# A change to a kernel

A Trainium2 kernel in Tile. Each change is traced through the code before it is run; then its result is given, and at the end why.

## The inputs

From the reference program:

~~~python
D_MODEL = 2048
BATCH = 1
SEQ = 256
DEPTH = 2
W_CONV = D_MODEL // 2
HEAD_DIM = 64
N_Q_HEADS = (D_MODEL // 2) // HEAD_DIM
N_KV_HEADS = N_Q_HEADS // 4
GQA_GROUP = N_Q_HEADS // N_KV_HEADS
W_ATT = N_Q_HEADS * HEAD_DIM
W_KV = N_KV_HEADS * HEAD_DIM
W_MIX = W_CONV + W_ATT
IN_SPLITS = [W_CONV, W_CONV, W_CONV, W_ATT, W_KV, W_KV, W_ATT]
W_IN = sum(IN_SPLITS)
CONV_WIDTH = 31
CONV_PAD = CONV_WIDTH // 2
WINDOW = 128
BLK = 128
NUM_BUCKETS = 32
MAX_DISTANCE = 128
PLE_DIM = 256
EPS = 1e-6
NEG = -1e30
N_MIXERS = 2
BLOCK = 128
NEG_INF = -1e30
RMS_EPS = 1e-6
FOX_HEAD_DIM = 64
FOX_HEADS = D_MODEL // FOX_HEAD_DIM
FOX_WIDTH = FOX_HEADS * FOX_HEAD_DIM
FOX_IN = 4 * FOX_WIDTH + FOX_HEADS
SWA_HEAD_DIM = 64
SWA_Q_HEADS = D_MODEL // SWA_HEAD_DIM
SWA_KV_HEADS = SWA_Q_HEADS // 8
SWA_GROUP = SWA_Q_HEADS // SWA_KV_HEADS
SWA_WINDOW = 128
SWA_WIDTH = SWA_Q_HEADS * SWA_HEAD_DIM
SWA_KV_WIDTH = SWA_KV_HEADS * SWA_HEAD_DIM
ROPE_THETA = 500000.0
def setup_inputs(seed=0):
    out = dict(first_inputs(seed))
    for name, value in second_inputs(seed + 1).items():
        if name != "x":
            out[name + "_2"] = value
    return out
def setup_inputs(seed=0):
    import zlib
    import numpy as np
    out = dict(_drawn_inputs(seed))
    spreads = {}
    factors = {'norm_g': 5.873,
     'conv_b': 4.519,
     'cln_g': 7.49,
     'cln_b': 8.0,
     'sink': 8.0,
     'pe_g': 4.456,
     'norm_g_2': 6.484,
     'swa_sinks_2': 35.066,
     'final_g_2': 7.501}
    for name, (base, spread) in spreads.items():
        noise = np.random.default_rng([zlib.crc32(name.encode()), seed]).standard_normal(out[name].shape)
        drawn = base * np.exp(spread * noise) if base else spread * noise
        out[name] = __import__('jax').numpy.asarray(drawn.astype(out[name].dtype))
    for name, factor in factors.items():
        out[name] = (out[name] * factor).astype(out[name].dtype)
    return out
~~~

## The kernel

This version passes the check below.

~~~python
from contextlib import ExitStack
import numpy as np
import concourse.bass as bass
import concourse.tile as tile
from concourse import mybir
from concourse._compat import with_exitstack
from concourse.masks import make_identity
F32 = mybir.dt.float32
F32R = mybir.dt.float32r
AF = mybir.ActivationFunctionType
ALU = mybir.AluOpType
PSUM = bass.MemoryType.PSUM
DRAM = bass.MemoryType.DRAM
P = 128
T = 256
D = 2048
KC = D // P
NP = KC // 2
EPS = 1e-6
NEG = -1e30
TAPS = 31
PAD = TAPS // 2
AW = T + 2 * PAD
ROPE_HALF = 8
ROPE_THETA = 500000.0
CONV_PER_TICK = 4
WAIT_P, WAIT_V = 4, 2
@with_exitstack
def block_kernel(ctx: ExitStack, tc: tile.TileContext, I, out):
    nc = tc.nc
    V, A, G, PE = nc.vector, nc.scalar, nc.gpsimd, nc.tensor
    def pool(name, bufs, **kw):
        return ctx.enter_context(tc.tile_pool(name=name, bufs=bufs, **kw))
    cp = pool("const", 1)
    hp = pool("state", 1)
    opp = pool("operand", 1)
    wp = pool("weights", 1)
    ap_ = pool("attn", 1)
    sp = pool("small", 2)
    pp = pool("psum", 1, space=PSUM)
    dp = pool("dram", 1, space=DRAM)
    def work(name, shape=(P, 2, T)):
        return ap_.tile(list(shape), F32, tag=name, bufs=3 if name == "t" else 2, name=name)
    def mm_bank():
        return pp.tile([P, 2, T], F32, tag="mm", bufs=2, name="mm")
    def s_bank():
        return pp.tile([P, 2, T], F32, tag="s", bufs=2, name="s")
    def pt_bank():
        return pp.tile([P, 2, T], F32, tag="pt", bufs=2, name="pt")
    def o_bank():
        return pp.tile([P, 2, T], F32, tag="o", bufs=1, name="o")
    def cv_bank():
        return pp.tile([P, 2, T], F32, tag="cv", bufs=1, name="cv")
    def op_pair():
        hi = opp.tile([P, 2, T], F32R, tag="oh", bufs=12, name="oh")
        lo = opp.tile([P, 2, T], F32R, tag="ol", bufs=12, name="ol")
        return hi, lo
    background = []
    def start(gen, delay=0):
        background.append([delay, gen])
    def tick():
        for item in list(background):
            item[0] -= 1
            while item[0] <= 0:
                try:
                    item[0] = next(item[1])
                except StopIteration:
                    background.remove(item)
                    break
    def drain(gens=None):
        while any(gens is None or item[1] in gens for item in background):
            tick()
    h = [hp.tile([P, 2, T], F32, tag=f"h{j}", name=f"h{j}") for j in range(NP)]
    vec = cp.tile([P, 8, KC], F32, name="vec")
    cvec = cp.tile([P, 3, 2, 8], F32, name="cvec")
    sinkb = cp.tile([P, 2, 16], F32, name="sinkb")
    ssinkb = cp.tile([P, 32], F32, name="ssinkb")
    nsinkb = cp.tile([P, 2, 16], F32, name="nsinkb")
    nssinkb = cp.tile([P, 32], F32, name="nssinkb")
    bf = cp.tile([32, 1], F32, name="bf")
    mask = cp.tile([P, T], F32, name="mask")
    rbx = cp.tile([33, 16], F32, name="rbx")
    selr = cp.tile([P, 32], F32, name="selr")
    sel = cp.tile([P, 32], F32R, name="sel")
    ident = cp.tile([P, P], F32, name="ident")
    ones = cp.tile([P, 2], F32, name="ones")
    onesq = cp.tile([P, P], F32, name="onesq")
    cwh = cp.tile([P, 2, 8, TAPS], F32, name="cwh")
    chalf = cp.tile([P, 3, 2, 8], F32, name="chalf")
    peh = cp.tile([P, 2, KC], F32, name="peh")
    fgn = cp.tile([P, KC], F32, name="fgn")
    bd = dp.tile([16, 512], F32, name="bd")
    bdr = dp.tile([16, P, 512], F32, name="bdr")
    def load_h(js):
        for j in js:
            nc.sync.dma_start(out=h[j], in_=I["x"][:, 2 * j:2 * j + 2, :])
    def load_consts():
        nc.sync.dma_start(out=cvec, in_=I["cvec"])
        cw = work("t", (P, 2, 8, TAPS))
        nc.sync.dma_start(out=cw, in_=I["convw"])
        V.tensor_scalar(out=cwh, in0=cw, scalar1=0.5, scalar2=None, op0=ALU.mult)
        V.tensor_scalar(out=chalf, in0=cvec, scalar1=0.5, scalar2=None, op0=ALU.mult)
    def load_more_consts():
        onehot = work("t", (33, 512))
        nc.sync.dma_start(out=onehot, in_=I["onehot"])
        nc.sync.dma_start(out=rbx[0:32, :], in_=I["rel_bias"])
        nc.sync.dma_start(out=sinkb, in_=I["sink"][None, :, :].broadcast_to([P, 2, 16]))
        nc.sync.dma_start(out=ssinkb, in_=I["swa_sinks_2"][0:1, :].broadcast_to([P, 32]))
        nc.sync.dma_start(out=bf, in_=I["bf"])
        nc.sync.dma_start(out=mask, in_=I["cmask"])
        nc.sync.dma_start(out=selr, in_=I["sel"])
        V.tensor_scalar(out=nsinkb, in0=sinkb, scalar1=-1.0, scalar2=None, op0=ALU.mult)
        V.tensor_scalar(out=nssinkb, in0=ssinkb, scalar1=-1.0, scalar2=None, op0=ALU.mult)
        V.tensor_scalar(out=peh, in0=vec[:, 2:4, :], scalar1=0.5, scalar2=None, op0=ALU.mult)
        V.tensor_tensor(out=fgn, in0=vec[:, 4, :], in1=vec[:, 5, :], op=ALU.mult)
        V.tensor_copy(out=sel, in_=selr)
        yield 2
        ps = o_bank()
        PE.matmul(out=ps[0:16].rearrange("p a t -> p (a t)"), lhsT=rbx, rhs=onehot,
                  start=True, stop=True)
        brow = work("t", (16, 512))
        V.tensor_copy(out=brow, in_=ps[0:16].rearrange("p a t -> p (a t)"))
        nc.sync.dma_start(out=bd, in_=brow)
        for g in range(4):
            yield 2
            nc.sync.dma_start(out=bdr[4 * g:4 * g + 4].rearrange("h p t -> p h t"),
                              in_=bd[None, 4 * g:4 * g + 4, :].broadcast_to([P, 4, 512]))
    def load_bias(g2):
        b = ap_.tile([P, 2, 3 * P], F32, tag="bias", bufs=2, name="bias")
        base = bdr[2 * g2:2 * g2 + 2]
        src = bass.AP(tensor=base.tensor, offset=base.offset + 127,
                      ap=[[511, P], [512 * P, 2], [1, 3 * P]])
        nc.sync.dma_start(out=b, in_=src)
        return b
    count = [0]
    early = {}
    def load_unit(src):
        raw = wp.tile([P, 1024], F32, tag="wraw", bufs=4, name="wraw")
        nc.sync.dma_start(out=raw, in_=src)
        return raw
    def unit(src, pool_every, key=None):
        raw = early.pop(key) if key in early else load_unit(src)
        hi = wp.tile([P, 1024], F32R, tag="whi", bufs=3, name="whi")
        lo = wp.tile([P, 1024], F32R, tag="wlo", bufs=3, name="wlo")
        A.copy(out=hi, in_=raw)
        count[0] += 1
        eng = G if pool_every and count[0] % pool_every == 0 else V
        eng.tensor_tensor(out=lo, in0=raw, in1=hi.bitcast(F32), op=ALU.subtract)
        return hi, lo
    def gemm_half(ps, w, chunk, a, kh, op, pool_every, first, last):
        hi, lo = unit(w[chunk, kh], pool_every, key=(w.tensor.name, w.offset, chunk, kh))
        for k in range(8):
            c = kh * 8 + k
            xh, xl = op[c // 2][0][:, c % 2, :], op[c // 2][1][:, c % 2, :]
            PE.matmul(out=ps[:, a, :], lhsT=hi[:, k * P:(k + 1) * P], rhs=xh,
                      start=(first and k == 0), stop=False)
            PE.matmul(out=ps[:, a, :], lhsT=hi[:, k * P:(k + 1) * P], rhs=xl,
                      start=False, stop=False)
        for k in range(8):
            c = kh * 8 + k
            xh = op[c // 2][0][:, c % 2, :]
            PE.matmul(out=ps[:, a, :], lhsT=lo[:, k * P:(k + 1) * P], rhs=xh,
                      start=False, stop=(last and k == 7))
        tick()
    def gemm_pair(w, pair, op, pool_every, khs=(0, 1)):
        ps = mm_bank()
        for a in range(2):
            for n, kh in enumerate(khs):
                gemm_half(ps, w, 2 * pair + a, a, kh, op, pool_every, n == 0, n == 1)
        return ps
    def gemm_two_pairs(w, pairs, op, pool_every, khs=(0, 1), before_second=None):
        ps = [mm_bank(), mm_bank()]
        order = [(0, 0, 0), (1, 0, 0), (0, 0, 1), (0, 1, 0), (0, 1, 1), (1, 0, 1), (1, 1, 0),
                 (1, 1, 1)]
        for i, (b, a, n) in enumerate(order):
            if n == 1 and before_second is not None:
                before_second()
                before_second = None
            gemm_half(ps[b], w, 2 * pairs[b] + a, a, khs[n], op, pool_every, n == 0, n == 1)
            if i == 4:
                yield ps[0]
        yield ps[1]
    def gemm_all(w, op, pool_every, khs=(0, 1), before_second=None):
        yield from gemm_two_pairs(w, (0, 1), op, pool_every, khs, before_second)
        for j in range(2, NP):
            yield gemm_pair(w, j, op, pool_every, khs)
    def gemm_tok(w, op, pool_every, second):
        pss = [mm_bank()[:, 0, :], second()[:, 0, :]]
        for u in range(4):
            hi, lo = unit(w[u], pool_every)
            for k in range(4):
                c = 4 * u + k
                for t in range(2):
                    xh = op[c // 2][0][:, c % 2, t * P:(t + 1) * P]
                    xl = op[c // 2][1][:, c % 2, t * P:(t + 1) * P]
                    wh, wl = hi[:, k * T:(k + 1) * T], lo[:, k * T:(k + 1) * T]
                    PE.matmul(out=pss[t], lhsT=xh, rhs=wh, start=(c == 0), stop=False)
                    PE.matmul(out=pss[t], lhsT=xl, rhs=wh, start=False, stop=False)
                    PE.matmul(out=pss[t], lhsT=xh, rhs=wl, start=False, stop=(c == KC - 1))
            tick()
        return pss
    def bc2(t):
        return t[:, None, :].broadcast_to([P, 2, T])
    def times_R(ps, R):
        z = work("z")
        V.tensor_tensor(out=z, in0=ps, in1=bc2(R), op=ALU.mult)
        return z
    def split_into(hi, lo, src, scale=None):
        if scale is None:
            A.copy(out=hi, in_=src)
            V.tensor_tensor(out=lo, in0=src, in1=hi.bitcast(F32), op=ALU.subtract)
        else:
            A.activation(out=hi, in_=src, func=AF.Copy, scale=scale)
            V.scalar_tensor_tensor(out=lo, in0=src, scalar=scale, in1=hi.bitcast(F32),
                                   op0=ALU.mult, op1=ALU.subtract)
    def split(src, scale=None):
        hi, lo = op_pair()
        split_into(hi, lo, src, scale)
        return hi, lo
    def scaled_split(src, gcols, on_dve=False):
        hi, lo = op_pair()
        for a in range(2):
            g = gcols[:, a:a + 1]
            if on_dve:
                V.tensor_scalar(out=hi[:, a, :], in0=src[:, a, :], scalar1=g, scalar2=None,
                                op0=ALU.mult)
            else:
                A.activation(out=hi[:, a, :], in_=src[:, a, :], func=AF.Copy, scale=g)
            V.scalar_tensor_tensor(out=lo[:, a, :], in0=src[:, a, :], scalar=g,
                                   in1=hi[:, a, :].bitcast(F32), op0=ALU.mult,
                                   op1=ALU.subtract)
        return hi, lo
    class SumSq:
        def __init__(self, tag="acc"):
            self.tag, self.acc = tag, None
        def add(self, src, gcols=None):
            first = self.acc is None
            if first:
                self.acc = ap_.tile([P, 2, T], F32, tag=self.tag, bufs=1, name="acc")
                sq = self.acc
            else:
                sq = work("t")
            if gcols is None:
                A.activation(out=sq, in_=src, func=AF.Square)
            else:
                for a in range(2):
                    A.activation(out=sq[:, a, :], in_=src[:, a, :], func=AF.Square,
                                 scale=gcols[:, a:a + 1])
            if not first:
                V.tensor_tensor(out=self.acc, in0=self.acc, in1=sq, op=ALU.add)
        def fold(self):
            V.tensor_tensor(out=self.acc[:, 0, :], in0=self.acc[:, 0, :], in1=self.acc[:, 1, :],
                            op=ALU.add)
        def add_chunk(self, src):
            sq = work("t", (P, T))
            A.activation(out=sq, in_=src, func=AF.Square)
            V.tensor_tensor(out=self.acc[:, 0, :], in0=self.acc[:, 0, :], in1=sq, op=ALU.add)
        def token_sums(self):
            ps = o_bank()
            for t in range(2):
                PE.matmul(out=ps[:, 0, 2 * t:2 * t + 2], lhsT=self.acc[:, 0, t * P:(t + 1) * P],
                          rhs=ones, start=True, stop=True)
            return ps[:, 0, 0:4:2]
    def rsqrt_small(v, n):
        y = sp.tile([P, n], F32, tag="rs_y", bufs=4, name="rs_y")
        iv, iy = v.bitcast(mybir.dt.int32), y.bitcast(mybir.dt.int32)
        V.tensor_scalar(out=iy, in0=iv, scalar1=1, scalar2=None, op0=ALU.arith_shift_right)
        V.tensor_scalar(out=iy, in0=iy, scalar1=-1, scalar2=0x5F3759DF, op0=ALU.mult, op1=ALU.add)
        for _ in range(3):
            t1 = sp.tile([P, n], F32, tag="rs_t", bufs=4, name="rs_t")
            V.tensor_tensor(out=t1, in0=y, in1=y, op=ALU.mult)
            V.scalar_tensor_tensor(out=t1, in0=t1, scalar=-0.5, in1=v, op0=ALU.mult, op1=ALU.mult)
            y2 = sp.tile([P, n], F32, tag="rs_y", bufs=4, name="rs_y")
            V.scalar_tensor_tensor(out=y2, in0=t1, scalar=1.5, in1=y, op0=ALU.add, op1=ALU.mult)
            y = y2
        return y
    def mean_eps(ps, n, extra=None):
        v = sp.tile([P, 2], F32, tag="rs_v", bufs=2, name="rs_v")
        if extra is not None:
            u = sp.tile([P, 2], F32, tag="rs_u", bufs=2, name="rs_u")
            V.tensor_tensor(out=u, in0=ps, in1=extra, op=ALU.mult)
            ps = u
        V.tensor_scalar(out=v, in0=ps, scalar1=1.0 / n, scalar2=EPS, op0=ALU.mult, op1=ALU.add)
        return v
    def to_rows(col, R):
        ps = o_bank()
        for t in range(2):
            PE.transpose(out=ps[:, 0, t * P:(t + 1) * P],
                         in_=col[:, t:t + 1].broadcast_to([P, P]), identity=ident)
        A.copy(out=R, in_=ps[:, 0, :])
    def row_tile(name):
        return ap_.tile([P, T], F32, tag="R", bufs=4, name=name)
    def norm_gen(ss, n, box, wait=(1, 2)):
        ss.fold()
        yield wait[0]
        box[0] = rsqrt_small(mean_eps(ss.token_sums(), n), 2)
        yield wait[1]
        R = row_tile("R")
        to_rows(box[0], R)
        box[1] = R
    def silu2(ps, R, name):
        z = times_R(ps, R)
        t = work("t")
        A.activation(out=t, in_=z, func=AF.Tanh, scale=0.5)
        g = work(name)
        V.scalar_tensor_tensor(out=g, in0=t, scalar=1.0, in1=z, op0=ALU.add, op1=ALU.mult)
        return g
    vv = ap_.tile([P, 3072], F32R, tag="vv", name="vv")
    vg = vv[:, 0:2560].rearrange("p (k g s d) -> p k g s d", k=2, g=4, s=5)
    vh, vl = (vv[:, 1536 * i:1536 * i + 1536].rearrange("p (k c s d) -> p k c s d", k=2, c=4, s=3)
              for i in range(2))
    kdh = ap_.tile([P, 2, 4, T], F32R, tag="kdh", name="kdh")
    kdl = ap_.tile([P, 4, T], F32R, tag="kdl", name="kdl")
    def attend_gen(q, k_of, c, mask_of, keys, gate, dst, vA=None, vB=None, shared_v=None,
                   sink=None, nsink=None, extra=None):
        sc = [s_bank(), s_bank()]
        for qt in range(2):
            n = keys[qt]
            qs = slice(qt * P, (qt + 1) * P)
            for hh in range(2):
                PE.matmul(out=sc[hh][:, qt, 0:n], lhsT=q[:, 2 * c + hh, qs],
                          rhs=k_of(hh)[0][:, 0:n], start=True, stop=False)
            for hh in range(2):
                r = slice(64 * hh, 64 * hh + 64)
                PE.matmul(out=sc[hh][:, qt, 0:n], lhsT=q[r, 2 * c + hh, qs],
                          rhs=k_of(hh)[1][:, 0:n], start=False, stop=(extra is None))
            if extra is not None:
                for hh in range(2):
                    l, r = extra(hh)
                    PE.matmul(out=sc[hh][:, qt, 0:n], lhsT=l, rhs=r[:, 0:n], start=False, stop=True)
        pr = ap_.tile([P, 2, 2, T], F32, tag="pr", bufs=2, name="pr")
        mx = sp.tile([P, 2, 2], F32, tag="mx", bufs=2, name="mx")
        for hh in range(2):
            for qt in range(2):
                n = keys[qt]
                V.tensor_tensor_reduce(out=pr[:, hh, qt, 0:n], in0=sc[hh][:, qt, 0:n],
                                       in1=mask_of(hh, qt), scale=1.0, scalar=NEG, op0=ALU.add,
                                       op1=ALU.max, accum_out=mx[:, hh, qt:qt + 1])
        negm = sp.tile([P, 2, 2], F32, tag="negm", bufs=2, name="negm")
        if sink is None:
            V.tensor_scalar(out=negm, in0=mx, scalar1=-1.0, scalar2=None, op0=ALU.mult)
        else:
            V.scalar_tensor_tensor(out=negm, in0=mx, scalar=-1.0,
                                   in1=nsink[:, :, None].broadcast_to([P, 2, 2]),
                                   op0=ALU.mult, op1=ALU.min)
        sm = sp.tile([P, 2, 2], F32, tag="sm", bufs=2, name="sm")
        for hh in range(2):
            for qt in range(2):
                n = keys[qt]
                A.activation(out=pr[:, hh, qt, 0:n], in_=pr[:, hh, qt, 0:n], func=AF.Exp,
                             bias=negm[:, hh, qt:qt + 1], accum_out=sm[:, hh, qt:qt + 1])
        if sink is not None:
            es = sp.tile([P, 2, 2], F32, tag="es", bufs=2, name="es")
            V.tensor_tensor(out=es, in0=negm, in1=sink[:, :, None].broadcast_to([P, 2, 2]),
                            op=ALU.add)
            A.activation(out=es, in_=es, func=AF.Exp)
            V.tensor_tensor(out=sm, in0=sm, in1=es, op=ALU.add)
        rd = sp.tile([P, 2, 2], F32, tag="rd", bufs=2, name="rd")
        V.reciprocal(out=rd, in_=sm)
        for hh in range(2):
            for qt in range(2):
                n = keys[qt]
                V.tensor_scalar(out=pr[:, hh, qt, 0:n], in0=pr[:, hh, qt, 0:n],
                                scalar1=rd[:, hh, qt:qt + 1], scalar2=None, op0=ALU.mult)
        yield WAIT_P
        pth, ptl = [], []
        for hh in range(2):
            ps = pt_bank()
            for kt in range(2):
                for qt in range(2):
                    if kt * P >= keys[qt]:
                        continue
                    PE.transpose(out=ps[:, kt, qt * P:(qt + 1) * P],
                                 in_=pr[:, hh, qt, kt * P:(kt + 1) * P], identity=ident)
            ph = ap_.tile([P, 2, T], F32R, tag="pth", bufs=2, name="pth")
            pl = ap_.tile([P, 2, T], F32R, tag="ptl", bufs=2, name="ptl")
            psf, phf, plf = (x.rearrange("p a t -> p (a t)") for x in (ps, ph, pl))
            spans = [(0, 512)] if keys[0] == T else [(0, 256), (384, 512)]
            for a, b in spans:
                A.copy(out=phf[:, a:b], in_=psf[:, a:b])
                V.tensor_tensor(out=plf[:, a:b], in0=psf[:, a:b], in1=phf[:, a:b].bitcast(F32),
                                op=ALU.subtract)
            pth.append(ph)
            ptl.append(pl)
        yield WAIT_V
        while gate[0] is None:
            yield 1
        gate_c = gate[0][:, c, :]
        o = o_bank()
        y = ap_.tile([P, T], F32, tag="y", bufs=2, name="y")
        if shared_v is None:
            todo = []
            for kt in range(2):
                q0 = 0 if kt * P < keys[0] else P
                for hh, v in ((0, vA), (1, vB)):
                    wh, wl = v(kt)
                    todo += [(o[:, 0, q0:], wh, pth[hh][:, kt, q0:]),
                             (o[:, 0, q0:], wh, ptl[hh][:, kt, q0:]),
                             (o[:, 0, q0:], wl, pth[hh][:, kt, q0:])]
            for n, (oo, l, r) in enumerate(todo):
                PE.matmul(out=oo, lhsT=l, rhs=r, start=(n == 0), stop=(n == len(todo) - 1))
            V.tensor_tensor(out=y, in0=o[:, 0, :], in1=gate_c, op=ALU.mult)
        else:
            for hh in range(2):
                for kt in range(2):
                    q0 = 0 if kt * P < keys[0] else P
                    l1 = shared_v(kt)[:, 64 + 64 * hh:192 + 64 * hh]
                    l2 = shared_v(kt)[:, 192 - 192 * hh:320 - 192 * hh]
                    PE.matmul(out=o[:, hh, q0:], lhsT=l1, rhs=pth[hh][:, kt, q0:],
                              start=(kt == 0), stop=False)
                    PE.matmul(out=o[:, hh, q0:], lhsT=l2, rhs=ptl[hh][:, kt, q0:], start=False,
                              stop=(kt == 1))
            ylo = ap_.tile([P, T], F32, tag="ylo", bufs=2, name="ylo")
            for hh in range(2):
                r = slice(64 * hh, 64 * hh + 64)
                A.copy(out=ylo[r], in_=o[64 - 64 * hh:128 - 64 * hh, hh, :])
                V.tensor_tensor(out=y[r], in0=o[r, hh, :], in1=ylo[r], op=ALU.add)
            V.tensor_tensor(out=y, in0=y, in1=gate_c, op=ALU.mult)
        split_into(dst[0][:, c, :], dst[1][:, c, :], y, 0.5)
    def q_stack(src):
        q = ap_.tile([P, 4, T], F32R, tag="q", bufs=2, name="q")
        for hh in range(2):
            r = slice(64 * hh, 64 * hh + 64)
            o = slice(64 - 64 * hh, 128 - 64 * hh)
            A.activation(out=q[r, hh::2, :], in_=src[r], func=AF.Copy, scale=0.125)
            V.scalar_tensor_tensor(out=q[o, hh::2, :], in0=src[r], scalar=0.125,
                                   in1=q[r, hh::2, :].bitcast(F32), op0=ALU.mult,
                                   op1=ALU.subtract)
        return q
    def zero_v():
        G.memset(vv.bitcast(F32), 0.0)
    def kdup(ks):
        hi, lo = kdh[:, 0], kdl
        for s in range(2):
            r = slice(64 * s, 64 * s + 64)
            o = slice(64 - 64 * s, 128 - 64 * s)
            A.copy(out=hi[r, s::2, :], in_=ks[r])
            V.tensor_tensor(out=lo[r, s::2, :], in0=ks[r], in1=hi[r, s::2, :].bitcast(F32),
                            op=ALU.subtract)
            A.copy(out=hi[o, s::2, :], in_=ks[r])
            V.tensor_copy(out=lo[o, s::2, :], in_=lo[r, s::2, :].bitcast(F32))
    def k_gqa(g):
        return lambda hh: (kdh[:, 0, g, :], kdl[64 * hh:64 * hh + 64, g, :])
    def v_gqa(pss, rcol):
        for t in range(2):
            src = pss[t].rearrange("p (g d) -> p g d", g=4)
            for s in (1, 3):
                A.activation(out=vg[:, t, :, s, :], in_=src, func=AF.Copy, scale=rcol[:, t:t + 1])
            V.scalar_tensor_tensor(out=vg[:, t, :, 2, :], in0=src, scalar=rcol[:, t:t + 1],
                                   in1=vg[:, t, :, 1, :].bitcast(F32), op0=ALU.mult,
                                   op1=ALU.subtract)
    def v_gqa_op(g):
        return lambda kt: vg[:, kt, g].rearrange("p s d -> p (s d)")
    class Next:
        def __init__(self, gcols, second=None):
            self.op, self.ss, self.gcols = [], SumSq("acc"), gcols
            self.second = second
            self.ss2 = SumSq("acc2") if second is not None else None
        def operand(self, j, on_dve=False):
            self.op.append(scaled_split(h[j], self.gcols[:, 2 * j:2 * j + 2], on_dve))
        def squares(self, j):
            self.ss.add(h[j])
            if self.second is not None:
                self.ss2.add(h[j], self.second[:, 2 * j:2 * j + 2])
        def __call__(self, j):
            self.operand(j)
            self.squares(j)
    def layer1(i, cur, nxt, PW=1, PO=3):
        w = I["w_in"][i]
        xop = cur.op
        VAL, GLU, AZ, Q, K, BZ = 0, 4, 8, 12, 16, 17
        apad = hp.tile([P, 8, AW], F32, tag="apad", name="apad")
        G.memset(apad[:, :, 0:PAD], 0.0)
        G.memset(apad[:, :, PAD + T:], 0.0)
        acc = [hp.tile([P, 2, T], F32, tag=f"ca{j}", name="ca") for j in range(4)]
        box = [None, None]
        if i:
            start(norm_gen(cur.ss, D, box))
        conv_ready = [0]
        def conv_gen():
            for j in range(4):
                while conv_ready[0] <= j:
                    yield 1
                cv = cv_bank()
                n = 0
                for tap in range(TAPS):
                    for a in range(2):
                        c = 2 * j + a
                        src = apad[:, c, tap:tap + T]
                        wt = cwh[:, i, c, tap:tap + 1]
                        if tap == 0:
                            V.tensor_scalar(out=cv[:, a, :], in0=src, scalar1=wt,
                                            scalar2=cvec[:, 0, i, c:c + 1], op0=ALU.mult,
                                            op1=ALU.add)
                        else:
                            V.scalar_tensor_tensor(out=cv[:, a, :], in0=src, scalar=wt,
                                                   in1=cv[:, a, :], op0=ALU.mult, op1=ALU.add)
                        n += 1
                        if n % CONV_PER_TICK == 0:
                            yield 1
                A.copy(out=acc[j], in_=cv)
            s = work("t")
            V.tensor_tensor(out=s, in0=acc[0], in1=acc[1], op=ALU.add)
            for j in range(2, 4):
                V.tensor_tensor(out=s, in0=s, in1=acc[j], op=ALU.add)
            yield 2
            ps = o_bank()
            for a in range(2):
                PE.matmul(out=ps[:, 0, :], lhsT=onesq, rhs=s[:, a, :], start=(a == 0),
                          stop=(a == 1))
            mu = row_tile("mu")
            A.activation(out=mu, in_=ps[:, 0, :], func=AF.Copy, scale=1.0 / 1024)
            lss = SumSq("acc2")
            for j in range(4):
                V.tensor_tensor(out=acc[j], in0=acc[j], in1=bc2(mu), op=ALU.subtract)
                lss.add(acc[j])
            lbox = [None, None]
            yield 1
            yield from norm_gen(lss, 1024, lbox)
            for j in range(4):
                V.tensor_tensor(out=acc[j], in0=acc[j], in1=bc2(lbox[1]), op=ALU.mult)
                t = work("t")
                for a in range(2):
                    c = 2 * j + a
                    A.activation(out=t[:, a, :], in_=acc[j][:, a, :], func=AF.Tanh,
                                 scale=chalf[:, 1, i, c:c + 1], bias=chalf[:, 2, i, c:c + 1])
                    V.tensor_scalar(out=acc[j][:, a, :], in0=acc[j][:, a, :],
                                    scalar1=cvec[:, 1, i, c:c + 1], scalar2=cvec[:, 2, i, c:c + 1],
                                    op0=ALU.mult, op1=ALU.add)
                V.scalar_tensor_tensor(out=acc[j], in0=t, scalar=1.0, in1=acc[j], op0=ALU.add,
                                       op1=ALU.mult)
                yield 1
        def conv_in(j, first=False):
            if first:
                pg, pv = None, None
                for ps in gemm_two_pairs(w, (GLU + j, VAL + j), xop, PW,
                                         before_second=lambda: None):
                    if pg is None:
                        pg = ps
                        if box[1] is None and not i:
                            pass
                        z = times_R(pg, box[1])
                        t = work("t")
                        A.activation(out=t, in_=z, func=AF.Tanh, scale=0.5)
                    else:
                        pv = ps
            else:
                pg = gemm_pair(w, GLU + j, xop, PW)
                z = times_R(pg, box[1])
                t = work("t")
                A.activation(out=t, in_=z, func=AF.Tanh, scale=0.5)
                pv = gemm_pair(w, VAL + j, xop, PW)
            z2 = times_R(pv, box[1])
            V.scalar_tensor_tensor(out=apad[:, 2 * j:2 * j + 2, PAD:PAD + T], in0=t, scalar=1.0,
                                   in1=z2, op0=ALU.add, op1=ALU.mult)
            conv_ready[0] = j + 1
        ybs, agens = [], []
        def attend(j):
            bias = [load_bias(2 * j), load_bias(2 * j + 1)]
            q = q_stack(times_R(gemm_pair(w, Q + j, xop, PW), box[1]))
            gate = [None]
            dst = op_pair()
            for c in range(2):
                hd = 4 * j + 2 * c
                b = bias[c]
                g = attend_gen(q, k_gqa(j), c,
                               lambda hh, qt, b=b: b[:, hh, P - P * qt:P - P * qt + T], (T, T),
                               gate, dst, shared_v=v_gqa_op(j), sink=sinkb[:, i, hd:hd + 2],
                               nsink=nsinkb[:, i, hd:hd + 2])
                start(g, 2 + 2 * c)
                agens.append(g)
            gate[0] = silu2(gemm_pair(w, BZ + j, xop, PW), box[1], "gate")
            ybs.append(dst)
        ea = [None]
        e = [None] * NP
        ess = SumSq("acc2")
        pq = [None]
        def ple_units(us, bank):
            if pq[0] is None:
                z = work("z")
                nc.sync.dma_start(out=z, in_=I["p"][i])
                pq[0] = ap_.tile([P, 4, T], F32R, tag="q", bufs=2, name="pq")
                split_into(pq[0][:, 0:2, :], pq[0][:, 2:4, :], z)
                yield 1
            ph, pl = pq[0][:, 0:2, :], pq[0][:, 2:4, :]
            for u in us:
                hi, lo = unit(I["w_pe"][i, u], PO)
                hi = hi.rearrange("p (k n) -> p k n", k=2)
                lo = lo.rearrange("p (k n) -> p k n", k=2)
                for b in range(2):
                    ps = bank()
                    for a in range(2):
                        cs = slice((2 * b + a) * P, (2 * b + a + 1) * P)
                        for k in range(2):
                            PE.matmul(out=ps[:, a, :], lhsT=hi[:, k, cs], rhs=ph[:, k, :],
                                      start=(k == 0), stop=False)
                            PE.matmul(out=ps[:, a, :], lhsT=hi[:, k, cs], rhs=pl[:, k, :],
                                      start=False, stop=False)
                            PE.matmul(out=ps[:, a, :], lhsT=lo[:, k, cs], rhs=ph[:, k, :],
                                      start=False, stop=(k == 1))
                    j = 2 * u + b
                    V.tensor_copy(out=e[j], in_=ps)
                    ess.add(ps)
                    yield 1
        def ple_late():
            yield from ple_units((2, 3), cv_bank)
            eb = [None, None]
            yield from norm_gen(ess, D, eb)
            for j in range(NP):
                for a in range(2):
                    V.scalar_tensor_tensor(out=e[j][:, a, :], in0=e[j][:, a, :],
                                           scalar=peh[:, i, 2 * j + a:2 * j + a + 1], in1=eb[1],
                                           op0=ALU.mult, op1=ALU.mult)
                yield 1
        if i == 0:
            gl = [None]
            def first_norm():
                for j in range(NP):
                    cur.squares(j)
                yield 1
                load_consts()
                yield from norm_gen(cur.ss, D, box, (1, 1))
                start(load_more_consts())
            start(first_norm())
        conv_in(0, first=True)
        cg = conv_gen()
        start(cg)
        kdup(times_R(gemm_pair(w, K, xop, PW), box[1]))
        v_gqa(gemm_tok(I["w_v"][i], xop, PW, s_bank), box[0])
        conv_in(1)
        attend(0)
        conv_in(2)
        conv_in(3)
        attend(1)
        attend(2)
        attend(3)
        for j in range(4):
            ps = gemm_pair(w, AZ + j, xop, PW)
            if j == 0:
                drain([cg])
                et = hp.tile([P, 4, 2, T], F32, tag="apad", name="ea")
                e[0:4] = [et[:, k] for k in range(4)]
                pg = ple_units((0, 1), cv_bank)
                start(pg, 1)
            g = silu2(ps, box[1], "gate")
            V.tensor_tensor(out=acc[j], in0=g, in1=acc[j], op=ALU.mult)
        drain(agens + [pg])
        yas = [split(acc[j], 0.25) for j in range(4)]
        e[4:8] = [hp.tile([P, 2, T], F32, tag=f"ca{j}", name="eb") for j in range(4)]
        yop = yas + ybs
        pl = ple_late()
        start(pl, 3)
        pop = []
        for j, ps in enumerate(gemm_all(I["w_out"][i], yop, PO, khs=(1, 0))):
            V.tensor_tensor(out=h[j], in0=ps, in1=h[j], op=ALU.add)
            pop.append(split(h[j]))
        drain([pl])
        for j, ps in enumerate(gemm_all(I["w_pg"][i], pop, PO)):
            t = work("t")
            A.activation(out=t, in_=ps, func=AF.Tanh, scale=0.5)
            V.scalar_tensor_tensor(out=t, in0=t, scalar=1.0, in1=e[j], op0=ALU.add, op1=ALU.mult)
            V.tensor_tensor(out=h[j], in0=h[j], in1=t, op=ALU.add)
            nxt(j)
    ctx.enter_context(tc.manual_schedule(engines={mybir.EngineType.PE}))
    nc.sync.dma_start(out=vec, in_=I["vec"])
    load_h(range(0, 4))
    wn = I["w_in"][0]
    for ch, kh in ((8, 0), (0, 0)):
        early[(wn.tensor.name, wn.offset, ch, kh)] = load_unit(wn[ch, kh])
    load_h(range(4, 8))
    make_identity(nc, ident)
    V.memset(ones, 1.0)
    V.memset(onesq, 1.0)
    V.memset(rbx[32:33, :], 1.0)
    zero_v()
    n0 = Next(vec[:, 0, :])
    for j in range(NP):
        n0.operand(j, on_dve=(j % 2 == 1))
    n1 = Next(vec[:, 1, :])
    layer1(0, n0, n1)
    n2 = Next(fgn, vec[:, 4, :])
    layer1(1, n1, n2)
    CK = (P, T)
    causal = lambda hh, qt: mask[:, P:T] if qt == 0 else mask
    PW, PO = 2, 3
    def y_pairs():
        eh = hp.tile([P, 4, 2, T], F32R, tag="apad", name="yh")
        return [op_pair() if j < 4 else
                (eh[:, j - 4], hp.tile([P, 2, T], F32R, tag=f"ca{j - 4}", name="yl"))
                for j in range(NP)]
    xop = n2.op
    R1 = row_tile("R1")
    R = row_tile("R")
    rcol = sp.tile([P, 2], F32, tag="rcol", name="rcol")
    def fox_norm():
        n2.ss.fold()
        n2.ss2.fold()
        yield 1
        c1 = rsqrt_small(mean_eps(n2.ss.token_sums(), D), 2)
        c1sq = sp.tile([P, 2], F32, tag="c1sq", name="c1sq")
        V.tensor_tensor(out=c1sq, in0=c1, in1=c1, op=ALU.mult)
        c2 = rsqrt_small(mean_eps(n2.ss2.token_sums(), D, extra=c1sq), 2)
        V.tensor_tensor(out=rcol, in0=c1, in1=c2, op=ALU.mult)
        yield 3
        to_rows(rcol, R)
        to_rows(c1, R1)
        zero_v()
    cneg = ap_.tile([P, T], F32R, tag="bias", bufs=2, name="cneg")
    def forget_gates():
        fraw = wp.tile([P, 1024], F32, tag="wraw", bufs=4, name="wraw")
        nc.sync.dma_start(out=fraw[:, 0:512], in_=I["w_f"])
        V.memset(fraw[:, 512:608], 0.0)
        fhi = wp.tile([P, 1024], F32R, tag="whi", bufs=3, name="whi")
        flo = wp.tile([P, 1024], F32R, tag="wlo", bufs=3, name="wlo")
        A.copy(out=fhi[:, 0:608], in_=fraw[:, 0:608])
        V.tensor_tensor(out=flo[:, 0:608], in0=fraw[:, 0:608], in1=fhi[:, 0:608].bitcast(F32),
                        op=ALU.subtract)
        fp = cv_bank()
        for c in range(KC):
            xh, xl = xop[c // 2][0][:, c % 2, :], xop[c // 2][1][:, c % 2, :]
            fh, fl = (x[:, 32 * c:32 * c + P] for x in (fhi, flo))
            PE.matmul(out=fp[:, 0, :], lhsT=fh, rhs=xh, start=(c == 0), stop=False)
            PE.matmul(out=fp[:, 0, :], lhsT=fh, rhs=xl, start=False, stop=False)
            PE.matmul(out=fp[:, 0, :], lhsT=fl, rhs=xh, start=False, stop=(c == KC - 1))
        fz = work("z", (32, T))
        V.tensor_tensor(out=fz, in0=fp[0:32, 0, :], in1=R[0:32, :], op=ALU.mult)
        V.tensor_scalar(out=fz, in0=fz, scalar1=bf[:, 0:1], scalar2=None, op0=ALU.add)
        fa = work("t", (32, T))
        A.activation(out=fa, in_=fz, func=AF.Abs)
        A.activation(out=fa, in_=fa, func=AF.Exp, scale=-1.0)
        A.activation(out=fa, in_=fa, func=AF.Ln, bias=1.0)
        V.tensor_scalar(out=fz, in0=fz, scalar1=0.0, scalar2=None, op0=ALU.min)
        V.tensor_tensor(out=fa, in0=fa, in1=fz, op=ALU.subtract)
        cur, nxt = fa, fz
        s = 1
        while s < T:
            V.tensor_copy(out=nxt[:, 0:s], in_=cur[:, 0:s])
            V.tensor_tensor(out=nxt[:, s:], in0=cur[:, s:], in1=cur[:, 0:T - s], op=ALU.add)
            cur, nxt = nxt, cur
            s *= 2
        for b in (0, 64):
            A.copy(out=cneg[b:b + 32, :], in_=cur)
            V.tensor_tensor(out=cneg[b + 32:b + 64, :], in0=cur, in1=cneg[0:32, :].bitcast(F32),
                            op=ALU.subtract)
    start(fox_norm())
    w = I["w_fox"]
    yop = y_pairs()
    def k_split(ps, b):
        ks = times_R(ps, R)
        kh, kl = kdh[:, b], kdl[:, 2 * b:2 * b + 2, :]
        for hh in range(2):
            r = slice(64 * hh, 64 * hh + 64)
            o = slice(64 - 64 * hh, 128 - 64 * hh)
            A.copy(out=kh[r, hh::2, :], in_=ks[r])
            V.tensor_tensor(out=kl[r], in0=ks[r], in1=kh[r, hh::2, :].bitcast(F32),
                            op=ALU.subtract)
            A.copy(out=kh[o, hh::2, :], in_=ks[r])
        return kh, kl
    for j in range(NP):
        b = j % 2
        if j == 0:
            qk = gemm_two_pairs(w, (0, 8), xop, PW)
            q = q_stack(times_R(next(qk), R))
            kh, kl = k_split(next(qk), b)
        else:
            q = q_stack(times_R(gemm_pair(w, j, xop, PW), R))
            kh, kl = k_split(gemm_pair(w, 8 + j, xop, PW), b)
        if j == 0:
            forget_gates()
        gate = [None]
        for c in range(2):
            hd = 4 * j + 2 * c
            k_of = lambda hh, c=c, kh=kh, kl=kl: (kh[:, 2 * c + hh, :],
                                                  kl[64 * hh:64 * hh + 64, c, :])
            vA, vB = (lambda kt, x=x, n=2 * b + c: tuple(
                v[:, kt, n].rearrange("p s d -> p (s d)")[:, x:x + P] for v in (vh, vl))
                for x in (0, 64))
            start(attend_gen(q, k_of, c, causal, CK, gate, yop[j], vA=vA, vB=vB,
                             extra=lambda hh, hd=hd: (
                                 sel[64 * hh:64 * hh + 64, hd + hh:hd + hh + 1]
                                 .broadcast_to([64, P]), cneg[64 * hh:64 * hh + 64])),
                  (2 if j else 4) + 2 * c)
        pss = gemm_tok(I["w_foxv"][j], xop, PW, cv_bank)
        for t in range(2):
            for c in range(2):
                src = pss[t].rearrange("p (c h d) -> p c h d", c=2, h=2)[:, c]
                dh, dl = (x[:, t, 2 * b + c, 0::2, :] for x in (vh, vl))
                A.activation(out=dh, in_=src, func=AF.Copy, scale=rcol[:, t:t + 1])
                V.scalar_tensor_tensor(out=dl, in0=src, scalar=rcol[:, t:t + 1],
                                       in1=dh.bitcast(F32), op0=ALU.mult, op1=ALU.subtract)
        gate[0] = silu2(gemm_pair(w, 16 + j, xop, PW), R, "gate")
        for a in range(2):
            V.scalar_tensor_tensor(out=h[j][:, a, :], in0=h[j][:, a, :],
                                   scalar=vec[:, 4, 2 * j + a:2 * j + a + 1], in1=R1,
                                   op0=ALU.mult, op1=ALU.mult)
    n3 = Next(vec[:, 6, :])
    for j, ps in enumerate(gemm_all(I["w_fox_out"], yop, PO, before_second=drain)):
        V.tensor_tensor(out=h[j], in0=ps, in1=h[j], op=ALU.add)
        n3(j)
    xop = n3.op
    box = [None, None]
    ropec = ap_.tile([P, T], F32, tag="bias", bufs=2, name="ropec")
    ropes = ap_.tile([P, T], F32, tag="bias", bufs=2, name="ropes")
    nc.sync.dma_start(out=mask, in_=I["smask"])
    nc.sync.dma_start(out=ropec, in_=I["ropec"])
    nc.sync.dma_start(out=ropes, in_=I["ropes"])
    def swa_norm():
        yield from norm_gen(n3.ss, D, box)
        V.tensor_tensor(out=ropec, in0=ropec, in1=box[1], op=ALU.mult)
        V.tensor_tensor(out=ropes, in0=ropes, in1=box[1], op=ALU.mult)
        zero_v()
    start(swa_norm())
    shuf = list(range(8, 16)) + list(range(0, 8)) + list(range(16, 32))
    def rope(ps):
        sh = work("t")
        V.stream_shuffle(out=sh, in_=ps, mask=shuf)
        z = work("z")
        V.tensor_tensor(out=z, in0=ps, in1=bc2(ropec), op=ALU.mult)
        V.tensor_tensor(out=sh, in0=sh, in1=bc2(ropes), op=ALU.mult)
        V.tensor_tensor(out=z, in0=z, in1=sh, op=ALU.add)
        return z
    w = I["w_swa"]
    yop = y_pairs()
    kq = gemm_two_pairs(w, (8, 0), xop, PW)
    kdup(rope(next(kq)))
    q0 = q_stack(rope(next(kq)))
    v_gqa(gemm_tok(I["w_swav"], xop, PW, cv_bank), box[0])
    for j in range(NP):
        q = q_stack(rope(gemm_pair(w, j, xop, PW))) if j else q0
        gate = [None]
        for c in range(2):
            hd = 4 * j + 2 * c
            start(attend_gen(q, k_gqa(j // 2), c, causal, CK, gate, yop[j],
                             shared_v=v_gqa_op(j // 2), sink=ssinkb[:, hd:hd + 2],
                             nsink=nssinkb[:, hd:hd + 2]), (2 if j else 1) + 2 * c)
        gate[0] = silu2(gemm_pair(w, 9 + j, xop, PW), box[1], "gate")
    fss = SumSq("acc")
    for j, ps in enumerate(gemm_all(I["w_swa_out"], yop, PO, before_second=drain)):
        if j < NP - 1:
            V.tensor_tensor(out=h[j], in0=ps, in1=h[j], op=ALU.add)
            fss.add(h[j])
            if j == NP - 2:
                fss.fold()
        else:
            for a in range(2):
                V.tensor_tensor(out=h[j][:, a, :], in0=ps[:, a, :], in1=h[j][:, a, :], op=ALU.add)
                fss.add_chunk(h[j][:, a, :])
        for a in range(2):
            A.activation(out=h[j][:, a, :], in_=h[j][:, a, :], func=AF.Copy,
                         scale=vec[:, 7, 2 * j + a:2 * j + a + 1])
    col = rsqrt_small(mean_eps(fss.token_sums(), D), 2)
    R = row_tile("R")
    to_rows(col, R)
    for j in range(NP):
        eng = G if j % 3 == 2 else V
        eng.tensor_tensor(out=h[j], in0=h[j], in1=bc2(R), op=ALU.mult)
        nc.sync.dma_start(out=out[:, 2 * j:2 * j + 2, :], in_=h[j])
def _consts():
    f32 = np.float32
    half, me = 16, 8
    rel = np.arange(512) - 255
    n = np.abs(rel)
    large = me + (np.log(np.maximum(n, 1) / me) / np.log(128 / me) * (half - me)).astype(np.int32)
    bucket = (rel > 0) * half + np.where(n < me, n, np.minimum(large, half - 1))
    onehot = np.zeros((33, 512), f32)
    inside = n <= 128
    onehot[bucket[inside], np.arange(512)[inside]] = 1.0
    onehot[32, ~inside] = NEG
    q = np.arange(P)[:, None]
    k = np.arange(P)[None, :]
    tri = np.where(k <= q, 0.0, NEG)
    cmask = np.concatenate([np.zeros((P, P)), tri], 1).astype(f32)
    smask = np.concatenate([np.where(k > q, 0.0, NEG), tri], 1).astype(f32)
    inv = f32(ROPE_THETA) ** (-np.arange(ROPE_HALF, dtype=f32) / f32(ROPE_HALF))
    ang = (np.arange(T, dtype=f32)[None, :] * inv.astype(f32)[:, None]).astype(f32)
    cos, sin = np.cos(ang).astype(f32), np.sin(ang).astype(f32)
    ropec, ropes = np.ones((P, T), f32), np.zeros((P, T), f32)
    for b in (0, 64):
        ropec[b:b + 8], ropec[b + 8:b + 16] = cos, cos
        ropes[b:b + 8], ropes[b + 8:b + 16] = -sin, sin
    sel = np.concatenate([np.eye(32, dtype=f32)] * 4, 0)
    return dict(onehot=onehot, cmask=cmask, smask=smask, ropec=ropec, ropes=ropes, sel=sel)
def _chunks(w):
    n = w.shape[1] // P
    return np.ascontiguousarray(
        w.reshape(2, 8, P, n, P).transpose(3, 0, 2, 1, 4).reshape(n, 2, P, 8 * P))
def _wide(w):
    n = w.shape[1] // T
    return np.ascontiguousarray(
        w.reshape(4, 4, P, n, T).transpose(3, 0, 2, 1, 4).reshape(n, 4, P, 4 * T))
def _cols(v):
    v = v.reshape(*v.shape[:-1], v.shape[-1] // P, P)
    return np.ascontiguousarray(np.moveaxis(v, -1, 0))
def kernel(**inputs):
    import concourse.bacc as bacc
    from concourse.bass_utils import run_bass_kernel_spmd
    a = {k: np.asarray(v) for k, v in inputs.items()}
    wi, fw, sw = a["w_in"], a["fox_w_in_2"][0], a["swa_w_in_2"][0]
    arr = {
        "x": np.ascontiguousarray(a["x"][0].T.reshape(KC, P, T).transpose(1, 0, 2)),
        "p": np.ascontiguousarray(
            a["p"][:, 0].transpose(0, 2, 1).reshape(2, 2, P, T).transpose(0, 2, 1, 3)),
        "vec": _cols(np.concatenate([a["norm_g"], a["pe_g"], a["final_g"][None], a["norm_g_2"],
                                     a["final_g_2"][None]], 0)),
        "cvec": _cols(np.stack([a["conv_b"], a["cln_g"], a["cln_b"]], 0)),
        "convw": np.ascontiguousarray(
            a["conv_w"].reshape(2, TAPS, 8, P).transpose(3, 0, 2, 1)),
        "sink": a["sink"],
        "swa_sinks_2": a["swa_sinks_2"],
        "bf": np.ascontiguousarray(a["fox_b_f_2"].reshape(32, 1)),
        "rel_bias": a["rel_bias"],
        "w_in": np.stack([_chunks(np.concatenate([wi[i][:, 0:4352], wi[i][:, 4608:]], 1))
                          for i in range(2)]),
        "w_v": np.stack([_wide(wi[i][:, 4352:4608])[0] for i in range(2)]),
        "w_out": np.stack([_chunks(a["w_out"][i]) for i in range(2)]),
        "w_pg": np.stack([_chunks(a["w_pg"][i]) for i in range(2)]),
        "w_pe": np.ascontiguousarray(
            a["w_pe"].reshape(2, 2, P, 4, 512).transpose(0, 3, 2, 1, 4).reshape(2, 4, P, 1024)),
        "w_fox": _chunks(np.concatenate([fw[:, 0:4096], fw[:, 6144:8192]], 1)),
        "w_foxv": _wide(fw[:, 4096:6144]),
        "w_f": np.ascontiguousarray(
            fw[:, 8192:8224].reshape(KC, P, 32).transpose(1, 0, 2).reshape(P, KC * 32)),
        "w_fox_out": _chunks(a["fox_w_out_2"][0]),
        "w_swa": _chunks(np.concatenate([sw[:, 0:2304], sw[:, 2560:]], 1)),
        "w_swav": _wide(sw[:, 2304:2560])[0],
        "w_swa_out": _chunks(a["swa_w_out_2"][0]),
    }
    arr.update(_consts())
    nc = bacc.Bacc("TRN2", target_bir_lowering=False, num_devices=1)
    ins, arrays = {}, {}
    for name, v in arr.items():
        v = np.ascontiguousarray(v)
        arrays[f"in_{name}"] = v
        ins[name] = nc.dram_tensor(f"in_{name}", v.shape, mybir.dt.from_np(v.dtype),
                                   kind="ExternalInput").ap()
    out = nc.dram_tensor("out_0", (P, KC, T), F32, kind="ExternalOutput").ap()
    with tile.TileContext(nc) as tc:
        block_kernel(tc, ins, out)
    r = run_bass_kernel_spmd(nc, [arrays], core_ids=[0])
    got = r.results[0]["out_0"]
    return np.ascontiguousarray(got.transpose(1, 0, 2).reshape(D, T).T)[None]
~~~

## The check

Each version is built for the chip and then run in the instruction-level simulator with its race detector on. The run must end, and the outputs must be finite and agree with the reference within bounds. A version can fail by a data race, a semaphore race, a deadlock, NaN or inf, wrong values, a read of memory that it has not written, or a refusal by the build. The simulator fills memory that was never written with NaN and refuses most reads of bytes that still belong to an earlier tile. Tile gives a tile its slot at its first write; tiles of one tag take their slots in the order in which the code first writes them, while other ready work may be reordered; a deadlock over slots is found when the kernel is built. The race detector takes semaphore waits and drains, with what follows from them, as order. Queue order serves between TensorE's matmuls and transposes, except in the row-tile case below; on another engine it does not order a compute instruction's write after an earlier compute instruction's read, whatever the distance. It also counts as data races, when nothing orders them, two engines on one PSUM bank and 32-partition quadrant, reads included; two matmuls from different row tiles of one tiling mode into one bank and quadrant; and two Pool instructions in which different Q7 cores both read or both write the same 16 partitions, the cores being counted from each operand's start partition. A wait on an engine's compute instruction covers its earlier compute instructions. Most reads of SBUF or PSUM bytes last written under another tensor's name are refused, padding included.

## Change 1, to the kernel above

~~~diff
--- before.py
+++ after.py
@@ -122,7 +122,7 @@
         V.tensor_copy(out=brow, in_=ps[0:16].rearrange("p a t -> p (a t)"))
         nc.sync.dma_start(out=bd, in_=brow)
         for g in range(4):
-            yield 2
+            yield 5
             nc.sync.dma_start(out=bdr[4 * g:4 * g + 4].rearrange("h p t -> p h t"),
                               in_=bd[None, 4 * g:4 * g + 4, :].broadcast_to([P, 4, 512]))
     def load_bias(g2):
@@ -503,7 +503,7 @@
             V.tensor_tensor(out=s, in0=acc[0], in1=acc[1], op=ALU.add)
             for j in range(2, 4):
                 V.tensor_tensor(out=s, in0=s, in1=acc[j], op=ALU.add)
-            yield 2
+            yield 3
             ps = o_bank()
             for a in range(2):
                 PE.matmul(out=ps[:, 0, :], lhsT=onesq, rhs=s[:, a, :], start=(a == 0),
@@ -515,8 +515,7 @@
                 V.tensor_tensor(out=acc[j], in0=acc[j], in1=bc2(mu), op=ALU.subtract)
                 lss.add(acc[j])
             lbox = [None, None]
-            yield 1
-            yield from norm_gen(lss, 1024, lbox)
+            yield from norm_gen(lss, 1024, lbox, (3, 3))
             for j in range(4):
                 V.tensor_tensor(out=acc[j], in0=acc[j], in1=bc2(lbox[1]), op=ALU.mult)
                 t = work("t")
@@ -581,7 +580,7 @@
                 nc.sync.dma_start(out=z, in_=I["p"][i])
                 pq[0] = ap_.tile([P, 4, T], F32R, tag="q", bufs=2, name="pq")
                 split_into(pq[0][:, 0:2, :], pq[0][:, 2:4, :], z)
-                yield 1
+                yield 3
             ph, pl = pq[0][:, 0:2, :], pq[0][:, 2:4, :]
             for u in us:
                 hi, lo = unit(I["w_pe"][i, u], PO)
@@ -635,14 +634,17 @@
         attend(2)
         attend(3)
         for j in range(4):
-            ps = gemm_pair(w, AZ + j, xop, PW)
+            g = silu2(gemm_pair(w, AZ + j, xop, PW), box[1], "gate")
             if j == 0:
+                g0 = g
+                continue
+            if j == 1:
                 drain([cg])
+                V.tensor_tensor(out=acc[0], in0=g0, in1=acc[0], op=ALU.mult)
                 et = hp.tile([P, 4, 2, T], F32, tag="apad", name="ea")
                 e[0:4] = [et[:, k] for k in range(4)]
                 pg = ple_units((0, 1), cv_bank)
                 start(pg, 1)
-            g = silu2(ps, box[1], "gate")
             V.tensor_tensor(out=acc[j], in0=g, in1=acc[j], op=ALU.mult)
         drain(agens + [pg])
         yas = [split(acc[j], 0.25) for j in range(4)]
@@ -663,11 +665,12 @@
             nxt(j)
     ctx.enter_context(tc.manual_schedule(engines={mybir.EngineType.PE}))
     nc.sync.dma_start(out=vec, in_=I["vec"])
-    load_h(range(0, 4))
     wn = I["w_in"][0]
-    for ch, kh in ((8, 0), (0, 0)):
-        early[(wn.tensor.name, wn.offset, ch, kh)] = load_unit(wn[ch, kh])
-    load_h(range(4, 8))
+    load_h([0])
+    early[(wn.tensor.name, wn.offset, 8, 0)] = load_unit(wn[8, 0])
+    load_h([1, 2, 3])
+    early[(wn.tensor.name, wn.offset, 0, 0)] = load_unit(wn[0, 0])
+    load_h([4, 5, 6, 7])
     make_identity(nc, ident)
     V.memset(ones, 1.0)
     V.memset(onesq, 1.0)
@@ -695,7 +698,7 @@
     def fox_norm():
         n2.ss.fold()
         n2.ss2.fold()
-        yield 1
+        yield 2
         c1 = rsqrt_small(mean_eps(n2.ss.token_sums(), D), 2)
         c1sq = sp.tile([P, 2], F32, tag="c1sq", name="c1sq")
         V.tensor_tensor(out=c1sq, in0=c1, in1=c1, op=ALU.mult)
@@ -823,16 +826,17 @@
     yop = y_pairs()
     kq = gemm_two_pairs(w, (8, 0), xop, PW)
     kdup(rope(next(kq)))
-    q0 = q_stack(rope(next(kq)))
+    q = q_stack(rope(next(kq)))
     v_gqa(gemm_tok(I["w_swav"], xop, PW, cv_bank), box[0])
     for j in range(NP):
-        q = q_stack(rope(gemm_pair(w, j, xop, PW))) if j else q0
         gate = [None]
         for c in range(2):
             hd = 4 * j + 2 * c
             start(attend_gen(q, k_gqa(j // 2), c, causal, CK, gate, yop[j],
                              shared_v=v_gqa_op(j // 2), sink=ssinkb[:, hd:hd + 2],
                              nsink=nssinkb[:, hd:hd + 2]), (2 if j else 1) + 2 * c)
+        if j < NP - 1:
+            q = q_stack(rope(gemm_pair(w, j + 1, xop, PW)))
         gate[0] = silu2(gemm_pair(w, 9 + j, xop, PW), box[1], "gate")
     fss = SumSq("acc")
     for j, ps in enumerate(gemm_all(I["w_swa_out"], yop, PO, before_second=drain)):
~~~

### Trace

1. Hunks in order.
- `load_more_consts`: each `bdr` group write comes 5 ticks after the last, not 2 (DRAM tiles `bd`, `bdr`).
- `conv_gen`: 3 ticks between the sum `s` (tag "t") and its matmul into the `o` bank.
- `norm_gen(lss, 1024, lbox, (3, 3))` replaces a `yield 1` plus the default (1, 2). Touches "acc2", "rs_y", the `o` bank and tag "R".
- `ple_units`: 3 ticks between the split of `pq` (tag "q") and the matmuls.
- AZ loop: the j=0 gate is held as `g0`; the drain of `cg` and the `apad` reuse move to j=1.
- Prologue: loads of `h` and of two early units are interleaved.
- `fox_norm`: `yield 2` replaces `yield 1`. Touches `rcol`, `R`, `R1`, `vv`.
- SWA loop: `q` for j+1 is made after the generators of j are started (tag "q", bufs=2).

2. The tick rule. `item[0] -= 1`, then `while item[0] <= 0: item[0] = next(...)`. A generator started with delay 0 runs at the next tick; `yield n` resumes it n ticks later. `gemm_half` ticks once at its end, so `gemm_pair` gives 4 ticks; `gemm_tok` ticks once per unit itself, which gives 4. `gemm_two_pairs` gives 8 in all, its first bank being handed out at `if i == 4`, after tick 5.

3. Is each `bdr` group written before `load_bias` reads it? In layer 0 `first_norm` runs at ticks 1, 2, 3, 4, and at 4 it sets `box[1]` and starts `load_more_consts`. That runs at 5 and 7, and the groups are written at 12, 17, 22, 27. The main line reaches tick 8 after `conv_in(0)`, 12 after K, 16 after V and 24 after `conv_in(1)`. `attend(0)` therefore reads group 0 after tick 24 and `attend(1)` reads group 1 after tick 48. All groups are in time.

4. Convolution window. `cg` starts after tick 8, and a pair takes 62 operations with 15 yields. Pair 0 runs over ticks 9 to 24, pair 1 over 25 to 40, pair 2 over 41 to 56, pair 3 over 56 to 71. At 71 `s` is written; at 74 it is multiplied. Between them only `silu2` of `attend(3)`, after tick 72, takes a "t" tile. Three slots cover two live tiles, so no PE instruction waits on a later one here.

5. The norm then runs fold at 74, `rsqrt_small` at 77 and `to_rows` at 80, with the pair loop at 80 to 83 and the end at 84. Does anything take four "rs_y" tiles between 77 and 80? No other norm runs then: `ple_late` is started later. `lss.acc` is last read at 77, before `ess` first takes "acc2".

6. The gate slots. The gate of `attend(3)` is set after 72 and read at 76 and 78, its generators running at 70/74/76 and 72/76/78. `g0` comes after 76 and takes the slot of the `attend(2)` gate, read at 68 and 70. The j=1 gate comes after tick 80, when both reads of the `attend(3)` gate are already traced. `g0` is used at j=1 after `drain([cg])`, so `acc[0]` is complete, and j=2 can have its slot. The fall-through line multiplies `acc[1]` by its own `g`. No factor is lost or doubled.

7. `et` on tag "apad": the last tap read is at tick 71, the first write to `e[0]` after the drain. `ple_units` runs at 85, then 88 to 91; `pq` stays in one "q" slot and no new `q` is asked for in that layer. `drain(agens + [pg])` finishes it before `yas`. Both layers have this timeline.

8. Prologue: keys (8, 0) and (0, 0) are still stored with the same source, and `wraw` has 4 slots. All of `h[0..7]` are loaded before the `n0.operand` loop. The hunk changes only order.

9. Fox norm. `start(fox_norm())` has delay 0, and nothing between it and `qk = gemm_two_pairs(w, (0, 8), xop, PW)` ticks; the two-pair generator begins at `next(qk)`.
- Tick 1: both `fold()` calls, then `yield 2`.
- Tick 2: counter 1.
- Tick 3: `c1`, `c2`, `rcol`, then `yield 3`.
- Ticks 4 and 5: counters 2 and 1.
- Tick 6: `to_rows(rcol, R)`, `to_rows(c1, R1)`, `zero_v()`.

Formerly the three parts fell at 1, 2 and 5.

10. When is `R` first read? `q = q_stack(times_R(next(qk), R))` runs when `next(qk)` returns `ps[0]`, after i=4, hence after exactly 5 ticks. `times_R` issues `V.tensor_tensor(out=z, in0=ps, in1=bc2(R), op=ALU.mult)`. Could an earlier write cover these bytes? `R = row_tile("R")` is a fresh tile, and its only writer is `A.copy(out=R, ...)` within `to_rows`, traced at tick 6. Dependencies follow trace order, so the multiply has no producer and the later copy merely becomes a write after that read. Tile orders what is recorded; it cannot move the producer ahead. With four slots in tag "R", any bytes found there belong to an earlier row tile such as `mu` or a layer R. The read is of unwritten data or another tile's data, on every schedule.

11. Does a drain rescue it? `drain` is called only inside `gemm_all` as `before_second` much later, and this `gemm_two_pairs` call passes none. `next(qk)` for K comes after tick 8 and would see `R`; the q read alone is early.

12. SWA, briefly. Generators of j hold the old `q`, their score matmuls fall at ticks 2 and 4 (1 and 3 for j=0), and the next `q_stack` comes after 4 further ticks. Two "q" slots suffice. The gate is now set after 8 ticks, so c=0 idles at `while gate[0] is None` while c=1 asks for "pth" slots at tick 8 (7 for j=0). Those are freed by c=0's value matmuls at tick 9, which need no tile from c=1, so no PE cycle appears on the printed lines, provided other ready ScalarE work may pass the waiting copy. `rope` still reads `ropec` after `swa_norm`, whose timing is unchanged.

13. Weighing. The longer waits in layers 0 and 1 stay inside their windows, and the SWA reordering shows no certain fault. The fox wait misses its deadline by one tick: `R` is read by the first q product before `to_rows` has been issued. That is certain and comes first. The forecast is a refused read of memory unwritten under that tile's name; the less likely form is a failure in the build over a tile read before it has a slot.

Verdict before the run: it reads memory that it has not written, or goes out of bounds (chance of passing: 3 in 100).

### Result

The version read memory that it had not written, or went out of bounds.

~~~text
RuntimeError: Attempt to read data for sbuf tensor R_12348 (id: 1547) accessed memory that's potentially conflicting with
  - mu_9410 (line 292, id: 1170)
~~~

## Trying a fix

Steps 9 and 10 already found this: `R_12348` (id 1547) is the fox `R`, read by the q product after tick 5 but written at tick 6. Its slot still holds `mu_9410` (line 292, id 1170), the convolution mean. The new `yield 2` sets it off. A repair can bring `to_rows` back to tick 5; shortening the second wait keeps the longer first one.

~~~diff
--- before.py
+++ after.py
@@ -705,5 +705,5 @@
         c2 = rsqrt_small(mean_eps(n2.ss2.token_sums(), D, extra=c1sq), 2)
         V.tensor_tensor(out=rcol, in0=c1, in1=c2, op=ALU.mult)
-        yield 3
+        yield 2
         to_rows(rcol, R)
         to_rows(c1, R1)
~~~

The parts of `fox_norm` now fall at ticks 1, 3 and 5, and the fifth tick runs before `next(qk)` hands out its bank, so `R` has its writer before `times_R`. `zero_v` returns to its old tick. The remaining risk is the SWA loop, where c=1 asks for "pth" slots one or two ticks before c=0 frees them; the fox loop already does this from j=1 on. The other moved waits fit their windows. Chance of passing: 92 in 100.

The patched version passed the check.

The run confirms that with `to_rows` traced at tick 5 the refused read is gone; the patched version was not run on a chip. The patch cures the fault and gives up one tick between `rcol` and `to_rows`, keeping the change's longer first wait. The forecast's "one or two ticks before c=0 frees them" fails for the last j: there c=0 goes first, in the same tick. The printed code shows no other place to mend.

## Why change 1 failed

By the code, a dependency follows the order in which instructions are traced, and a generator's instructions are traced only when its tick comes. A tile's writer must therefore be traced before its first read; where a generator writes and the main line reads, the write must fall at or before the last tick ahead of that read.

Before the change `yield 1` and `yield 3` put `to_rows` inside the tick of the fifth `gemm_half`, just in time.

A chip would be harmed too: by the code nothing puts the write before the read, so the first q would be scaled by whatever those bytes held (not run).

The trace in hindsight. Steps 9 and 10 decided it, and both recount correctly.

Step 11 is false in "`drain` is called only inside `gemm_all`": `layer1` also calls `drain([cg])`, `drain(agens + [pg])` and `drain([pl])`. All are traced before `start(fox_norm())`, so its conclusion holds. Step 12's "The gate is now set after 8 ticks" is false for the last j: `if j < NP - 1` skips the next q there, and the gate comes after 4 ticks, as before the change. That only removes the wait, so the conclusion is untouched.

The result settles step 13's alternative: the build went through and a run refused the read. The patched version keeps the SWA reordering and the other longer waits and passed, so the "pth" doubt in step 12, which leaned on the scheduler letting other ScalarE work pass, is closed for the simulator.

To carry over. When a wait changes in a generator that writes a tile the main line also reads, add up the ticks to the write and compare them with the ticks before the first traced read, including a bank handed out early as at `if i == 4`.
